# A change to a kernel

A Trainium2 kernel in raw Bass. Each change is traced through the code before it is run; then its result is given, and at the end why.

## The inputs

From the reference program:

~~~python
D_MODEL = 1024
BATCH = 1
SEQ = 256
DEPTH = 1
PLE_DIM = 256
D_POOL = 512
POOL_WINDOWS = (2, 4, 8, 16)
N_POOL_GROUPS = len(POOL_WINDOWS)
POOL_GROUP = D_POOL // N_POOL_GROUPS
D_ATTN = D_MODEL - D_POOL
N_HEADS = 8
HEAD_DIM = D_ATTN // N_HEADS
MOBA_BLOCK = 256
MOBA_TOPK = 3
Q_CHUNK = 32
NUM_BUCKETS = 32
MAX_DISTANCE = 128
D_FF = 2816
CONV_WIDTH = 3
EPS = 1e-6
D_IN = D_POOL + 3 * D_ATTN
DEPTH_2 = 2
CONV_WIDTH_2 = 512
CONV_K = 3
SWA_HEADS = 8
SWA_KV_HEADS = 2
SWA_HEAD_DIM = 64
WINDOW = 128
SWA_BLOCK = 128
GLA_HEADS = 4
GLA_DK = 64
GLA_DV = 128
GLA_GATE_RANK = 16
GLA_GATE_TAU = 16.0
GLA_CHUNK = 64
MLA_HEADS = 4
MLA_Q_RANK = 256
MLA_KV_RANK = 128
MLA_NOPE = 64
MLA_ROPE = 32
MLA_V = 128
MLA_BLOCK = 128
ROPE_THETA = 10000.0
D_FF_2 = ((-(-8 * D_MODEL // 3) + 255) // 256) * 256
ALPHA = (2.0 * DEPTH_2) ** 0.25
BETA = (8.0 * DEPTH_2) ** -0.25
LN_EPS = 1e-5
RMS_EPS = 1e-6
N_EVEN = (DEPTH_2 + 1) // 2
N_ODD = DEPTH_2 // 2
EVEN_IN = sum(EVEN_SPLITS)
def setup_inputs(seed=0):
    out = dict(first_inputs(seed))
    for name, value in second_inputs(seed + 1).items():
        if name != "x":
            out[name + "_2"] = value
    return out
def setup_inputs(seed=0):
    import zlib
    import numpy as np
    out = dict(_drawn_inputs(seed))
    spreads = {}
    factors = {'conv_b': 3.52,
     'ev_sinks_2': 8.0,
     'od_gla_w_gate_2': 3.902,
     'od_gla_b_gate_2': 8.0,
     'od_gla_norm_g_2': 8.0,
     'od_mla_q_norm_g_2': 8.0,
     'od_mla_kv_norm_g_2': 8.0}
    for name, (base, spread) in spreads.items():
        noise = np.random.default_rng([zlib.crc32(name.encode()), seed]).standard_normal(out[name].shape)
        drawn = base * np.exp(spread * noise) if base else spread * noise
        out[name] = __import__('jax').numpy.asarray(drawn.astype(out[name].dtype))
    for name, factor in factors.items():
        out[name] = (out[name] * factor).astype(out[name].dtype)
    return out
~~~

## The kernel

This version passes the check below. Parts that the changes do not touch are left out, as marked.

~~~python
from contextlib import ExitStack
import math
import numpy as np
import concourse.bass as bass
from concourse import mybir
F32 = mybir.dt.float32
F32R = mybir.dt.float32r
U8 = mybir.dt.uint8
ALU = mybir.AluOpType
ACT = mybir.ActivationFunctionType
AX_X = mybir.AxisListType.X
P = 128
SEQ = 256
D = 1024
NCH = D // P
PLE = 256
HEADS, DH = 8, 64
# ... lines 18 to 20 left out
RMS_EPS, LN_EPS = 1e-6, 1e-5
BUCKETS, MAX_DISTANCE = 32, 128
GLA_H, GLA_CHUNK, GLA_TAU = 4, 64, 16.0
MLA_H, MLA_QK = 4, 96
NEG, LOWEST = -1e30, -3e38
UNIT = 1024
SLOTS = 6
# ... lines 28 to 39 left out
def centred(u):
    for first in (U_EV_OUT, U_OD_OUT):
        if first <= u < first + 8:
            return True
    for first in (U_FFN2, U_FFN3):
# ... lines 45 to 57 left out
class Cursor:
# ... lines 59 to 65 left out
    def leave(self, turns):
        assert self.n - self.start == self.per, (self.n, self.start, self.per)
        self.n, self.turn = self.start + self.per * turns, None
class Chain:
    def __init__(self, eng, sem):
        self.eng, self.sem, self.count = eng, sem, Cursor()
    def done(self, ins):
        self.count.n += 1
        return ins.then_inc(self.sem, 1)
    def settle(self):
        self.eng.wait_ge(self.sem, self.count.at())
def build(nc, d, out):
    with ExitStack() as ctx:
        def sb(name, shape, dt=F32):
            return ctx.enter_context(nc.sbuf_tensor(name, shape, dt))
        def sem(name):
            return ctx.enter_context(nc.semaphore(name))
        raw = sb("raw", [P, SLOTS, UNIT])
        w_hi = sb("w_hi", [P, SLOTS, UNIT], F32R)
        w_lo = sb("w_lo", [P, SLOTS, UNIT], F32R)
# ... lines 86 to 89 left out
        mix_hi = sb("mix_hi", [P, NCH, SEQ], F32R)
        mix_lo = sb("mix_lo", [P, NCH, SEQ], F32R)
        y = sb("y", [P, NCH, SEQ])
        sq = sb("sq", [P, NCH, SEQ])
        proj = sb("proj", [P, 16, SEQ])
        vtok = sb("vtok", [P, 2, 512])
        rinv = sb("rinv", [P, 512])
# ... lines 97 to 102 stand in the diff
        pair_stat = sb("pair_stat", [P, 2, 16])
        work = sb("work", [P, 17, SEQ])
        row_mean = sb("row_mean", [P, SLOTS])
        shift_col = sb("shift_col", [P, 4])
        x_sum = sb("x_sum", [P, 4, SEQ])
        vec = sb("vec", [P, N_VEC])
        ident = sb("ident", [P, P])
# ... lines 110 to 119 left out
        ps = ctx.enter_context(nc.psum_tensor("ps", [P, 8, 512], F32))
# ... lines 121 to 129 left out
        h_hi, h_lo = mix_hi[:, 0:2, :], mix_lo[:, 0:2, :]
        p_hi, p_lo = mix_hi[:, 2:4, :], mix_lo[:, 2:4, :]
# ... lines 132 to 138 left out
        key_query = proj[:, 4:8, :].rearrange("p a t -> p (a t)")
        faded = [flat[:, 3072:4096], proj[:, 12:16, :].rearrange("p a t -> p (a t)")]
        wide = bias[:, :, :].rearrange("p a b -> p (a b)")
        mq = wide[:, 0:1024].rearrange("p (h t) -> p h t", h=4)
# ... lines 143 to 164 stand in the diff
        def chunk(b, c):
            return ps[:, b, c * SEQ:c * SEQ + SEQ]
        def acc(c):
            return chunk(c // 2, c % 2)
        def pair(t, i):
            return t[:, 2 * i:2 * i + 2, :]
        def bank2(b):
            return ps[:, b, :].rearrange("p (c t) -> p c t", c=2)
        def vcol(name, c, n=1):
            at = VEC[name] + c
            return vec[:, at:at + n]
        def fp(ap):
            return ap.bitcast(F32)
        def over(ap, n):
            return ap.unsqueeze(1).to_broadcast([ap.shape[0], n, ap.shape[1]])
# ... lines 180 to 189 left out
        def _(sp):
            sp.dma_start(vec[:], d["vec"]).then_inc(S["vec_loaded"], 16)
            sp.dma_start(pair(x, 0), pair(d["x"], 0)).then_inc(x_loaded[0], 16)
            sp.dma_start(raw[:, 0, :], d["stream"][0]).then_inc(raw_loaded[0], 16)
            for i in range(1, 4):
                sp.dma_start(pair(x, i), pair(d["x"], i)).then_inc(x_loaded[i], 16)
# ... lines 196 to 207 left out
            for i in range(4):
                sp.wait_ge(S["result_ready"], i + 1)
                sp.dma_start(pair(out, i), pair(x, i)).then_inc(S["out_stored"], 16)
            sp.wait_ge(S["out_stored"], 64)
# ... lines 212 to 215 left out
        def _(pool):
            own = Chain(pool, S["x_own"])
            def chained(ins):
                own.done(ins)
                own.settle()
            def inverse_root(i):
# ... lines 222 to 236 stand in the diff
            pool.memset(minus_half[:], -0.5).then_inc(S["pool_const"], 1)
            pool.memset(pad_b[:, :, 0:16], 0.0).then_inc(S["pool_const"], 1)
            pool.memset(pad_c[:, :, 0:16], 0.0).then_inc(S["pool_const"], 1)
            pool.memset(u_pad[:, :, 0:16], 0.0).then_inc(S["pool_const"], 1)
            inverse_root(0)
# ... lines 242 to 253 left out
            def sum_x(j=None):
# ... lines 255 to 258 left out
                pool.tensor_tensor(x_sum[:, 0, :], x_sum[:, 0, :], x_sum[:, 1, :], ALU.add).then_inc(S["x_summed"], 1)
# ... lines 260 to 264 left out
            def normed_x(gain, shift, layer, scaled, j):
                pool.wait_ge(S["rinv_copied"], scaled)
# ... lines 267 to 270 left out
                for c in range(NCH):
                    chunk_passed(j + 6 + c)
                    pool.tensor_scalar(x[:, c, :], sq[:, c, :], vcol(gain, layer * 8 + c),
                                       vcol(shift, layer * 8 + c), ALU.mult, ALU.add).then_inc(S["x_normed"], 1)
                norms[0] += 1
# ... lines 276 to 302 stand in the diff
            def take():
                pe.wait_ge(S["split_done"], unit.at(1))
                return unit.n % SLOTS
            def given(last):
                last.then_inc(S["units_done"], 1)
                unit.n += 1
            def three(o, wh, wl, xh, xl, start, stop, **kw):
                pe.matmul(o, wh, xh, start=start, stop=False, **kw)
                pe.matmul(o, wh, xl, start=False, stop=False, **kw)
                return pe.matmul(o, wl, xh, start=False, stop=stop, **kw)
            def first_chunks(o, p, operand, hi=op_hi, lo=op_lo):
                slots = (unit.n % SLOTS, (unit.n + 1) % SLOTS)
                for part in (((0,), (1,)) if operand == 0 else ((0, 1),)):
                    pe.wait_ge(S["split_done"], unit.at(part[-1] + 1))
                    for k in range(NCH):
                        if k % 2 == 0:
                            pe.wait_ge(S["norm_hi"], 4 * operand + k // 2 + 1)
                        w = slice(k * P, k * P + P)
                        for i in part:
                            s, dst = slots[i], (o, p)[i]
                            pe.matmul(dst, w_hi[:, s, w], hi[:, k, :], start=k == 0, stop=False)
                            pe.matmul(dst, w_lo[:, s, w], hi[:, k, :], start=False, stop=False)
                for k in range(NCH):
                    if k % 2 == 0:
                        pe.wait_ge(S["operand_ready"], 4 * operand + k // 2 + 1)
                    w = slice(k * P, k * P + P)
                    m = [pe.matmul(dst, w_hi[:, s, w], lo[:, k, :], start=False, stop=k == NCH - 1)
                         for dst, s in zip((o, p), slots)]
                for last in m:
                    given(last)
            def out_chunk(o, hi=op_hi, lo=op_lo):
                s = take()
                for k in range(NCH):
# ... lines 336 to 346 stand in the diff
                if half != 0:
                    given(m)
            def token_unit(n, xh, xl, k0, kn, last, s=None, col=0, banks=(4, 5)):
                s = take()
# ... lines 351 to 365 left out
            def token_means(b, cols):
                parts = [(col, w, src) for col, w, chunks in cols for src in chunks]
                for i, (col, w, src) in enumerate(parts):
                    src = src() if callable(src) else src
# ... lines 370 to 372 left out
                m.then_inc(S["stat_done"], 1)
            def square_mean(b):
                def src(c):
                    if c % 4 == 0:
                        sums[0] += 1
                        pe.wait_ge(S["sq_summed"], sums[0])
                    return sq[:, c, :]
                token_means(b, [(0, 0, [lambda c=c: src(c) for c in (0, 1, 4)])])
            sums = [0]
            def spread(places):
                spreads[0] += 1
                pe.wait_ge(S["tok_rinv_ready"], spreads[0])
                for i, (col, b, at) in enumerate(places):
                    m = pe.matmul(bank(b, at, P), tok_rinv[:, col:col + 1].to_broadcast([P, P]), ident[:],
# ... lines 387 to 395 stand in the diff
                    out_chunk(bank(4 + 2 * c, 0, n), hi, lo)
# ... lines 397 to 403 stand in the diff
                square_mean(0)
                out_chunk(bank(6, 0, n), hi, lo)
                spread([(0, 0, SEQ), (1, 0, SEQ + P)])
                out_chunk(bank(7, 0, n), hi, lo)
                pe.wait_ge(S["rinv_copied"], scaled)
                down(0, j + 1, first=True)
                up(0)
                down(1, j + 2)
                up(1)
                turns = NFF // 2 - 3
                with pe.Fori(0, turns) as i:
                    unit.enter(i, 6)
                    down(0, i * 2 + (j + 3))
                    up(0)
                    down(1, i * 2 + (j + 4))
                    up(1)
                    unit.leave(turns)
                down(0, j + NFF - 3)
                up(0)
                if shifted:
                    pe.wait_ge(S["h_ready"], j + NFF - 2)
                    mean_of_x(chunk(6, 0))
                down(1, j + NFF - 2)
                if shifted:
                    pe.wait_ge(S["x_mean_copied"], x_means[0])
                up(1)
                down(0, j + NFF - 1)
                down(1, j + NFF, last=True)
                hidden.n += NFF
# ... lines 433 to 440 left out
            def pair_turn(g, mixed):
                pe.wait_ge(S["pair_scaled"], g + 1)
                pe.wait_ge(S["mix_ready"], mixed)
# ... lines 444 to 447 left out
            def pair_values(g, v):
                pe.wait_ge(S["pair_copied"], g + 1)
                rows, t = (slice(0, 64), slice(64, 128)), pair_probT[:, g % 2]
                for e in range(2):
                    pe.matmul(ps[rows[e], 6, 384:512], v(e, 0), t[:, e, 0:P], start=True, stop=True, skip_group_check=True)
                for e in range(2):
                    pe.matmul(ps[rows[e], 7, 384:512], v(e, 0), t[:, e, P:SEQ], start=True, stop=False, skip_group_check=True)
                for e in range(2):
# ... lines 456 to 461 stand in the diff
            for c in range(12):
                if c >= 4:
                    pe.wait_ge(S["evac"], EV_IN + c - 3)
                if c == 0:
# ... lines 466 to 480 left out
            for i in range(4):
                if i == 3:
                    pe.wait_ge(S["evac"], EV_IN + 12)
                    moba_scores(0)
                token_unit(512, op_hi, op_lo, 2 * i, 2, i == 3, banks=(6, 7))
                if i == 1:
                    pe.wait_ge(S["late_loaded"], 16 * len(late_consts))
                    pe.wait_ge(S["pooled"], 1)
                    pe.wait_ge(S["evac"], EV_IN + 10)
                    for g in range(4):
# ... lines 491 to 531 stand in the diff
                if c == 0:
                    first_chunks(chunk(0, 0), chunk(1, 0), 3)
                elif c > 1:
                    out_chunk(chunk(c % 4, 0))
# ... lines 536 to 541 left out
            pe.wait_ge(S["evac"], EV_EVEN + 17)
            swa_scores(0)
            pe.wait_ge(S["evac"], EV_EVEN + 18)
# ... lines 545 to 551 left out
            pe.wait_ge(S["evac"], EV_EVEN + 19)
# ... lines 553 to 572 left out
            first, second = slice(0, 64), slice(64, 128)
# ... lines 574 to 698 left out
            def gla_filler(c, mixed, half=None):
                pe.wait_ge(S["mix_ready"], mixed)
# ... lines 701 to 716 left out
            pe.wait_ge(S["mix_ready"], 22)
            mla_values(1)
            mix_filler(5, 22)
            mix_filler(6, 24)
            mix_filler(7, 24)
# ... lines 722 to 728 stand in the diff
            own = Chain(act, S["act_step"])
            unit, split, head_count, hidden = (Cursor() for _ in range(4))
            def split_hi():
                s, turn = split.n % SLOTS, split.n // SLOTS
                act.wait_ge(raw_loaded[s], 16 * turn + 16 if split.turn is None else split.turn * 16 + (16 * turn + 16))
                if split.turn is not None or split.n >= SLOTS:
                    act.wait_ge(S["units_done"], split.at(1 - SLOTS))
                if centred(split.n):
                    own.done(act.activation(w_hi[:, s, :], raw[:, s, :], ACT.Copy, scale=-1.0 / D,
                                            accum_out=row_mean[:, s:s + 1]))
# ... lines 739 to 750 left out
            def acc_complete(b):
                if b < 3:
                    accs[0] += 1
                    act.wait_ge(S["acc_done"], accs[0])
                else:
                    unit_done()
# ... lines 757 to 762 stand in the diff
                    if gain is None:
                        m = act.activation(pair(op_hi, i), pair(src, i), ACT.Copy)
                    else:
# ... lines 766 to 772 stand in the diff
            def normed_operand(gain, shift, layer):
                accs[0] += 3
                act.wait_ge(S["units_done"], unit.at(-2))
                act.activation(op_hi_wide[:, :, SEQ:], vcol(shift, layer * 8, 8).unsqueeze(2).to_broadcast([P, NCH, 2]),
                               ACT.Copy).then_inc(S["shift_hi"], 1)
                for i in range(4):
                    act.wait_ge(S["z_ready"], ln[0] * 4 + i + 1)
                    for c in (2 * i, 2 * i + 1):
                        m = act.activation(op_hi[:, c, :], y[:, c, :], ACT.Copy, scale=vcol(gain, layer * 8 + c))
                    m.then_inc(S["norm_hi"], 1)
# ... lines 783 to 786 left out
            def copy_mean(n, b=6):
                act.wait_ge(S["x_mean"], n)
                act.activation(x_mean_sb, chunk(b, 0), ACT.Copy).then_inc(S["x_mean_copied"], 1)
            def copy_out(dst, src, func=ACT.Copy, scale=1.0):
                act.activation(dst, src, func, scale=scale).then_inc(S["evac"], 1)
# ... lines 792 to 802 left out
            def pair_copy(g):
# ... lines 804 to 806 left out
                act.activation(pair_probT[:, g % 2], ps[:, 6:8, 0:384], ACT.Copy).then_inc(S["pair_copied"], 1)
# ... lines 808 to 825 left out
            def feed_forward(convolve, late=0, mean=0):
                j0 = hidden.n
                def hidden_chunk(c, j):
                    for part in range(2):
                        step(ahead=not skip[0])
                        skip[0] -= skip[0] > 0
                    act.wait_ge(S["conv_done"], j + (j0 + 1))
                    if convolve:
                        m = act.activation(gate[:, c, :], conv[:, c, :], ACT.Gelu_apprx_tanh)
                    else:
                        m = act.activation(gate[:, c, :], gate_n[:, c, :], ACT.Silu, bias=shift_col[:, c:c + 1])
                    m.then_inc(S["gate_act"], 1)
                skip = [late]
                hidden_chunk(0, 0)
                hidden_chunk(1, 1)
                step()
                hidden_chunk(0, 2)
                step()
                hidden_chunk(1, 3)
                turns = NFF // 2 - 3
                per = sum(centred(split.n + i) for i in range(6))
                with act.Fori(0, turns) as i:
                    unit.enter(i, 6)
                    split.enter(i, 6)
                    own.count.enter(i, per)
                    step()
                    hidden_chunk(0, i * 2 + 4)
                    step()
                    hidden_chunk(1, i * 2 + 5)
                    unit.leave(turns)
                    split.leave(turns)
                    own.count.leave(turns)
                step()
                hidden_chunk(0, NFF - 2)
                if mean:
                    copy_mean(mean)
                step()
                hidden_chunk(1, NFF - 1)
                step(ahead=not late)
                step(ahead=not late)
                hidden.n = j0 + NFF
# ... lines 867 to 871 left out
            for i in range(4):
# ... lines 873 to 875 left out
                m.then_inc(S["norm_hi"], 1)
# ... lines 877 to 886 left out
                        act.dma_start(ap, d[name]).then_inc(S["late_loaded"], 16)
            v_units = unit.n
            def moba_values_ready():
                act.wait_ge(S["units_done"], v_units)
# ... lines 891 to 913 stand in the diff
                unit_done()
                copy_out(proj[:, c, :] if c < 16 else (swa_k, swa_v)[c - 16], chunk(c % 4, 0),
                         scale=DH ** -0.5 if 12 <= c < 16 else 1.0)
                if c == 9:
# ... lines 918 to 925 left out
            def fade(i):
# ... lines 927 to 929 left out
                act.activation(gee[:, i % 2, :], bank(6 + i % 2), ACT.Exp, scale=1.0 / GLA_TAU).then_inc(S["fade"], 1)
            for c in range(10):
# ... lines 932 to 939 left out
                if c == 4:
                    for i in range(4):
                        act.wait_ge(S["x_scaled"], i + 1)
                        for k in (2 * i, 2 * i + 1):
                            act.activation(x[:, k, :], sq[:, k, :], ACT.Identity, bias=vcol("ln_ffn_b", k),
                                           scale=vcol("ln_ffn_g", k)).then_inc(S["x_normed"], 1)
# ... lines 946 to 951 left out
                if c == 7:
                    for i in range(4):
                        act.wait_ge(S["x_normed"], 8 + 2 * i + 2)
                        act.activation(pair(mix_hi, i), pair(x, i), ACT.Copy).then_inc(S["vop_hi"], 1)
                if c == 8:
                    act.wait_ge(S["evac"], EV_ODD + 8)
                    own.done(act.activation(sq[:, 4:6, :], proj[:, 0:2, :], ACT.Square))
                    act.activation(sq[:, 6, :], proj[:, 3, :], ACT.Square).then_inc(S["mla_sq"], 1)
# ... lines 960 to 964 left out
            act.activation(op_hi[:, 4:7, :], y[:, 0:3, :], ACT.Copy).then_inc(S["mla_hi"], 1)
# ... lines 966 to 974 left out
            for b in range(2):
                m = act.activation(mq[0:64, 2 * b:2 * b + 2, :], ps[0:64, b, :].rearrange("p (c t) -> p c t", c=2), ACT.Copy,
                                   scale=MLA_QK ** -0.5)
            m.then_inc(S["mla_evac"], 1)
            act.wait_ge(S["evac"], EV_ODD + 10)
# ... lines 980 to 983 left out
            for a in range(2):
                act.activation(pair(sq, a), bank2(2 + a), ACT.Square).then_inc(S["gla_sq"], 1)
# ... lines 986 to 988 left out
            for i in range(2):
                step()
                unit_done()
                act.activation(proj[:, 10 + i, :], chunk(7 - i, 0), ACT.Silu).then_inc(S["gr_done"], 1)
# ... lines 993 to 1012 left out
            for i in range(4):
                act.wait_ge(S["z_ready"], ln[0] * 4 + i + 1)
                squares(i, pair(y, i))
            for i in range(4):
                act.wait_ge(S["scaled"], i + 1)
                for c in (2 * i, 2 * i + 1):
                    m = act.activation(x[:, c, :], sq[:, c, :], ACT.Identity, bias=vcol("ln_ffn_b", 8 + c))
                m.then_inc(S["result_ready"], 1)
            assert unit.n == UNITS and split.n == UNITS, (unit.n, split.n)
        @block.vector
        def _(dve):
            own = Chain(dve, S["dve_step"])
            unit, split, stats, hidden, head_count, ln = (Cursor() for _ in range(6))
            hi_n, means, acc_n = [0], [0], [0]
            def split_lo():
                s = split.n % SLOTS
                dve.wait_ge(S["split_hi_done"], split.at(1))
                if centred(split.n):
                    m = dve.scalar_tensor_tensor(w_lo[:, s, :], raw[:, s, :], row_mean[:, s:s + 1], fp(w_hi[:, s, :]),
                                                 ALU.add, ALU.subtract)
                else:
                    m = dve.tensor_tensor(w_lo[:, s, :], raw[:, s, :], fp(w_hi[:, s, :]), ALU.subtract)
# ... lines 1035 to 1042 left out
            def chained(ins):
                own.done(ins)
                own.settle()
            def acc_complete(b):
                if b < 3:
                    accs[0] += 1
                    dve.wait_ge(S["acc_done"], accs[0])
                else:
                    unit_done()
            accs = [0]
            def sum_squares(half):
                i = 2 * half
                sq_seen[0] += 2
                dve.wait_ge(S["sq_ready"], sq_seen[0])
                m = dve.tensor_tensor(pair(sq, i), pair(sq, i), pair(sq, i + 1), ALU.add)
                if half:
                    chained(m)
# ... lines 1060 to 1077 stand in the diff
                if callable(src):
                    for c in (2 * i, 2 * i + 1):
                        m = src(c)
# ... lines 1081 to 1116 stand in the diff
            def layer_norm(gain, shift, layer, final=False):
                k = ln.n
                ln.n += 1
                if not final:
# ... lines 1121 to 1125 left out
                for b in range(4):
                    acc_complete(b)
                    dve.scalar_tensor_tensor(pair(y, b), pair(x, b), ALPHA, bank2(b), ALU.mult, ALU.add
                                             ).then_inc(S["z_ready"], 1)
                if final:
# ... lines 1131 to 1136 left out
                    dve.wait_ge(S["spread_done"], stats.n)
# ... lines 1138 to 1148 left out
            def put_mix(c, n, src, to_hi=mix_hi, to_lo=mix_lo):
                hi, lo = to_hi[:, c:c + n, :], to_lo[:, c:c + n, :]
                chained(dve.tensor_copy(hi, src))
                dve.tensor_tensor(lo, src, fp(hi), ALU.subtract).then_inc(S["mix_ready"], n)
# ... lines 1153 to 1157 left out
            def pair_shift(g, tile, sink):
# ... lines 1159 to 1162 left out
                for b, cols in enumerate((slice(0, P), slice(P, 384))):
                    for e in range(2):
                        i = 2 * b + e
                        m = dve.tensor_tensor_reduce(pair_logit[:, r, e, cols], ps[:, 4 + e, cols], tile[:, e, cols], 1.0,
                                                     vcol("sinks", g % 4 + 4 * e) if sink else LOWEST, ALU.add, ALU.max,
                                                     accum_out=pair_stat[:, r, i:i + 1])
# ... lines 1169 to 1193 left out
            def pair_mix(g, turned):
# ... lines 1195 to 1197 left out
                src = ps[:, 6:8, 384:512][:, :, ::-1] if turned else ps[:, 6:8, 384:512]
                chained(dve.tensor_copy(hi, src))
                dve.tensor_tensor(lo, src, fp(hi), ALU.subtract).then_inc(S["mix_ready"], 1)
# ... lines 1201 to 1219 left out
                step()
            def copy_rinv(b):
                rinvs[0] += 1
                dve.wait_ge(S["spread_done"], stats.n)
# ... lines 1224 to 1231 stand in the diff
                copy_rinv(0)
            def split_p():
                dve.wait_ge(S["p_hi_done"], 1)
                dve.tensor_tensor(p_lo, pt[:], fp(p_hi), ALU.subtract).then_inc(S["p_split"], 1)
            def feed_forward(convolve, late=0):
                j0 = hidden.n
                skip = [late]
                def wcol(at, j):
                    return vec[:, bass.ds(j + (VEC["conv_w"] + at), 1)] if not isinstance(j, int) else \
                        vec[:, j + VEC["conv_w"] + at:j + VEC["conv_w"] + at + 1]
# ... lines 1242 to 1248 stand in the diff
                            skip[0] -= skip[0] > 0
                        if part == 0:
                            unit_done()
                            g = gate_n[:, c, :]
                            if convolve:
# ... lines 1254 to 1258 left out
                                dve.scalar_tensor_tensor(conv[:, c, 2:], g[:, 0:SEQ - 2], wcol(0, j), conv[:, c, 2:],
                                                         ALU.mult, ALU.add).then_inc(S["conv_done"], 1)
# ... lines 1261 to 1303 left out
            for i in range(4):
# ... lines 1305 to 1309 left out
                m.then_inc(S["operand_ready"], 1)
# ... lines 1311 to 1316 left out
            for c in range(16):
                step()
                if c == 0:
# ... lines 1320 to 1323 left out
                    dve.wait_ge(S["spread_done"], 1)
                    chained(dve.tensor_copy(rinv[:, 0:SEQ], chunk(6, 1)))
                if 4 <= c < 8:
# ... lines 1327 to 1329 left out
                    dve.scalar_tensor_tensor(q_out[:, :, ::-1], q_in, DH ** -0.5, q_rinv, ALU.mult, ALU.mult
                                             ).then_inc(S["evac"], 1)
                elif c < 12:
                    unit_done()
                    dve.tensor_tensor(u_pad[:, c, 16:] if c < 4 else proj[:, c, :], chunk(c % 4, 0), rinv[:, 0:SEQ],
                                      ALU.mult).then_inc(S["evac"], 1)
                if c == 5:
                    dve.wait_ge(S["evac"], EV_IN + 4)
# ... lines 1338 to 1354 left out
                if c == 14:
                    dve.wait_ge(S["pool_mixed"], 1)
                    for g in range(4):
                        src = chunk(g // 2, g % 2)
                        chained(dve.tensor_scalar(mix_hi[:, g, :], src, vcol("pool_scale", g), None, ALU.mult))
                        dve.scalar_tensor_tensor(mix_lo[:, g, :], src, vcol("pool_scale", g), fp(mix_hi[:, g, :]),
                                                 ALU.mult, ALU.subtract).then_inc(S["mix_ready"], 1)
# ... lines 1362 to 1376 stand in the diff
            for i in range(4):
                lo_piece(i, x)
            for c in range(18):
                step()
                if c == 12:
                    dve.wait_ge(S["evac"], EV_EVEN + 12)
# ... lines 1383 to 1498 left out
            turned, scale = sq[lo_q, 4:8, :], MLA_QK ** -0.5
# ... lines 1500 to 1602 left out
def constants():
# ... lines 1604 to 1606 left out
    half = BUCKETS // 2
# ... lines 1608 to 1658 left out
~~~

## The check

Each version is built for the chip and then run in the instruction-level simulator with its race detector on. The run must end, and the outputs must be finite and agree with the reference within bounds. A version can fail by a data race, a semaphore race, a deadlock, NaN or inf, wrong values, a read of memory that it has not written, or a refusal by the build. The simulator fills memory that was never written with NaN and refuses most reads of bytes that still belong to an earlier tile.

## Change 1, to the kernel above

~~~diff
--- before.py
+++ after.py
@@ -97,6 +97,9 @@
         tok_var = sb("tok_var", [P, 8])
         tok_rinv = sb("tok_rinv", [P, 8])
         tok_ffn = sb("tok_ffn", [P, 2])
+        row_sq = sb("row_sq", [P, 4])
+        row_var = sb("row_var", [P, 2])
+        row_root = sb("row_root", [P, 2])
         first = sb("first", [P, 1])
         minus_half = sb("minus_half", [P, 8])
         bias = sb("bias", [P, HEADS, 384])
@@ -143,22 +146,24 @@
         mk = wide[:, 1024:2048].rearrange("p (h t) -> p h t", h=4)
         mv = wide[:, 2048:3072].rearrange("p (t n) -> p t n", t=2)
         swa_k, swa_v = y[:, 0, :], y[:, 1, :]
+        y_tok = y[:, :, :].rearrange("p a b -> p (a b)").rearrange("p (t n) -> p t n", t=2)
         gla_o = proj[:, 12:16, :].rearrange("p (a c) t -> p a (c t)", a=2)
         names = """vec_loaded consts_loaded late_loaded pool_const table_ready table_copied table_stored bias_loaded
             pair_scored pair_read pair_shift pair_exp pair_scaled pair_turned pair_copied pair_summed v_turned
             split_hi_done split_done units_done sq_ready sq_summed mean_done
             stat_done var_ready tok_rinv_ready spread_done x_ready norm_hi operand_ready acc_free z_ready centred evac
+            row_sq_ready row_var_ready row_root_ready rows_dve rows_act rows_turned
             pooled pool_mixed mix_ready conv_done gate_act h_ready scaled
             p_hi_done p_split sig_done gate_z softplus_done gate_summed span_done fade faded faded_cleared
             level_done level_kept v_copied gla_out gla_sq gla_copied gla_normed gr_done
             mla_sq mla_normed rinv_ready mla_hi mla_split rope_done mla_evac
             shift_hi x_own x_scaled x_normed x_summed x_mean x_mean_copied x_centred vop_hi vop_lo
-            act_step dve_step result_ready acc_done pool_step rinv_copied out_stored""".split()
+            act_step dve_step result_ready acc_done rinv_copied out_stored""".split()
         S = {n: sem(n) for n in names}
         raw_loaded = [sem(f"raw_loaded_{s}") for s in range(SLOTS)]
         EV_IN, EV_EVEN, EV_ODD = 0, 14, 14 + 19
         x_loaded = [sem(f"x_loaded_{i}") for i in range(4)]
-        STATISTICS = (2, 2, 2, 2, 2, 2, 4, 8, 2, 2)
+        STATISTICS = (2, 2, 2, 2, 4, 8, 2, 2)
         x_mean_sb = x_sum[:, 1, :]
         def bank(b, a=0, n=512):
             return ps[:, b, a:a + n]
@@ -222,15 +227,12 @@
                 n = STATISTICS[i]
                 pool.wait_ge(S["var_ready"], i + 1)
                 m = pool.tensor_tensor(tok_rinv[:, 0:n], tok_var[:, 0:n], minus_half[:, 0:n], ALU.pow)
-                if i == 2:
-                    m.then_inc(S["pool_step"], 1)
-                    pool.wait_ge(S["pool_step"], 1)
-                    m = pool.tensor_copy(tok_ffn[:], tok_rinv[:, 0:2])
-                if i == 3:
-                    m.then_inc(S["pool_step"], 1)
-                    pool.wait_ge(S["pool_step"], 2)
-                    m = pool.tensor_tensor(tok_rinv[:, 0:2], tok_rinv[:, 0:2], tok_ffn[:], ALU.mult)
                 m.then_inc(S["tok_rinv_ready"], 1)
+            def row_roots(n):
+                for t in range(2):
+                    pool.wait_ge(S["row_var_ready"], 2 * n + t + 1)
+                    pool.tensor_tensor(row_root[:, t:t + 1], row_var[:, t:t + 1], minus_half[:, 0:1], ALU.pow
+                                       ).then_inc(S["row_root_ready"], 1)
             pool.memset(mean_w[:, 0, :], 1.0 / D).then_inc(S["pool_const"], 1)
             pool.memset(mean_w[:, 1, :], 1.0 / 256).then_inc(S["pool_const"], 1)
             pool.memset(mean_w[:, 2, :], 1.0 / 128).then_inc(S["pool_const"], 1)
@@ -276,27 +278,28 @@
                 pool.wait_ge(S["x_normed"], 8 * norms[0])
                 sum_x(j + 14)
             norms = [0]
-            for i in range(1, 4):
-                inverse_root(i)
+            row_roots(0)
+            inverse_root(1)
+            row_roots(1)
             pool.wait_ge(S["operand_ready"], 16)
             sum_x()
             centre_x(1)
-            inverse_root(4)
+            inverse_root(2)
             normed_x("ln_mix_g", "ln_mix_b", 0, 2, NFF)
             centre_x(2)
             pool.memset(faded[0], 0.0).then_inc(S["faded_cleared"], 1)
-            inverse_root(5)
+            inverse_root(3)
             norms[0] += 1
             pool.wait_ge(S["x_normed"], 8 * norms[0])
             sum_x()
-            inverse_root(6)
+            inverse_root(4)
             pool.wait_ge(S["vop_lo"], 4)
             centre_x(3)
-            inverse_root(7)
-            inverse_root(8)
+            inverse_root(5)
+            inverse_root(6)
             normed_x("ln_mix_g", "ln_mix_b", 1, 4, 2 * NFF)
             centre_x(4)
-            inverse_root(9)
+            inverse_root(7)
         @block.tensor
         def _(pe):
             unit, sq_count, hidden, head_count = Cursor(), Cursor(), Cursor(), Cursor()
@@ -336,11 +339,36 @@
                     w = slice(k * P, k * P + P)
                     m = three(o, w_hi[:, s, w], w_lo[:, s, w], hi[:, k, :], lo[:, k, :], k == 0, k == NCH - 1)
                 given(m)
-            def in_chunk(xh, xl, first, last, by_bank=True, half=None):
+            def row_chunk(xh, xl, first, last, half=None):
+                s = take()
+                for t in range(2) if half is None else (half,):
+                    a, b = xh[:, t * P:t * P + P], xl[:, t * P:t * P + P]
+                    for f in range(2):
+                        n = slice(f * 512, f * 512 + 512)
+                        pe.matmul(bank(2 * t + f), a, w_hi[:, s, n], start=first, stop=False)
+                        pe.matmul(bank(2 * t + f), a, w_lo[:, s, n], start=False, stop=False)
+                        m = pe.matmul(bank(2 * t + f), b, w_hi[:, s, n], start=False, stop=last)
+                        if last and t + f < 2:
+                            m.then_inc(S["acc_done"], 1)
+                if half != 0:
+                    given(m)
+            def turn_rows(n):
+                for f in range(2):
+                    for t in range(2):
+                        if f == 0 and t == 1:
+                            pe.wait_ge(S["rows_act"], n + 1)
+                        else:
+                            pe.wait_ge(S["rows_dve"], 3 * n + (1, 3)[f])
+                        for c in range(4 * f, 4 * f + 4):
+                            m = pe.transpose(ps[:, c // 2, c % 2 * SEQ + t * P:c % 2 * SEQ + t * P + P],
+                                             y_tok[:, t, c * P:c * P + P], ident[:])
+                            if t and c % 2:
+                                m.then_inc(S["rows_turned"], 1)
+            def in_chunk(xh, xl, first, last, by_bank=True, half=None, base=0):
                 s = take()
                 for c in range(NCH) if half is None else range(4 * half, 4 * half + 4):
                     w = slice(c * P, c * P + P)
-                    m = three(acc(c), w_hi[:, s, w], w_lo[:, s, w], xh, xl, first and c % 2 == 0, last,
+                    m = three(chunk(base + c // 2, c % 2), w_hi[:, s, w], w_lo[:, s, w], xh, xl, first and c % 2 == 0, last,
                               skip_group_check=True)
                     if last and by_bank and c in (1, 3, 5):
                         m.then_inc(S["acc_done"], 1)
@@ -387,9 +415,6 @@
                                   start=True, stop=True)
                 m.then_inc(S["spread_done"], 1)
             spreads = [0]
-            def mean_square(b):
-                square_mean(b)
-                spread([(0, b, SEQ), (1, b, SEQ + P)])
             def feed_forward(operand, free, scaled, shifted=True):
                 hi, lo, n = (op_hi_wide, op_lo_wide, SEQ + 2) if shifted else (op_hi, op_lo, SEQ)
                 def up(c):
@@ -397,7 +422,7 @@
                     out_chunk(bank(5 + 2 * c, 0, n), hi, lo)
                 def down(c, j, first=False, last=False):
                     pe.wait_ge(S["h_ready"], j)
-                    in_chunk(h_hi[:, c, :], h_lo[:, c, :], first, last)
+                    (in_chunk if shifted else row_chunk)(h_hi[:, c, :], h_lo[:, c, :], first, last)
                 j = hidden.n
                 first_chunks(bank(4, 0, n), bank(5, 0, n), operand, hi, lo)
                 pe.wait_ge(S[free[0]], free[1])
@@ -456,6 +481,9 @@
                     m = pe.matmul(ps[rows[e], 7, 384:512], v(e, 1), t[:, e, SEQ:384], start=False, stop=True,
                                   skip_group_check=True)
                 m.then_inc(S["pair_summed"], 1)
+            def row_filler(c, mixed, half=None):
+                pe.wait_ge(S["mix_ready"], mixed)
+                row_chunk(mix_hi[:, c, :], mix_lo[:, c, :], c == 0, c == 7, half=half)
             def mix_filler(c, mixed, half=None):
                 pe.wait_ge(S["mix_ready"], mixed)
                 in_chunk(mix_hi[:, c, :], mix_lo[:, c, :], c == 0, c == 7, half=half)
@@ -491,41 +519,41 @@
                         m = pe.matmul(chunk(g // 2, g % 2), wpool[:, g, :], proj[:, g, :], start=True, stop=True)
                     m.then_inc(S["pool_mixed"], 1)
             moba_scores(1)
-            mix_filler(0, 4)
+            row_filler(0, 4)
             pe.wait_ge(S["evac"], EV_IN + 14)
             pair_turn(0, 4)
             moba_scores(2)
-            mix_filler(1, 4)
+            row_filler(1, 4)
             moba_values(0)
-            mix_filler(2, 4)
+            row_filler(2, 4)
             pair_turn(1, 5)
             moba_scores(3)
-            mix_filler(3, 4)
+            row_filler(3, 4)
             moba_values(1)
-            mix_filler(4, 5, 0)
+            row_filler(4, 5, 0)
             pair_turn(2, 6)
-            mix_filler(4, 5, 1)
+            row_filler(4, 5, 1)
             moba_values(2)
-            mix_filler(5, 6)
+            row_filler(5, 6)
             pair_turn(3, 7)
-            mix_filler(6, 7, 0)
+            row_filler(6, 7, 0)
             moba_values(3)
-            mix_filler(6, 7, 1)
-            mix_filler(7, 8)
-            mean_square(7)
-            feed_forward(1, ("acc_free", 1), 1, shifted=False)
-            mean_square(7)
-            pe.wait_ge(S["acc_free"], 2)
+            row_filler(6, 7, 1)
+            row_filler(7, 8)
+            turn_rows(0)
+            feed_forward(1, ("x_ready", 4), 1, shifted=False)
             pe.wait_ge(S["p_split"], 1)
-            for c in range(2):
-                in_chunk(p_hi[:, c, :], p_lo[:, c, :], c == 0, c == 1, by_bank=False)
+            in_chunk(p_hi[:, 0, :], p_lo[:, 0, :], True, False, base=4)
+            turn_rows(1)
+            in_chunk(p_hi[:, 1, :], p_lo[:, 1, :], False, True, by_bank=False, base=4)
+            pe.wait_ge(S["x_ready"], 8)
             for c in range(NCH):
                 if c >= 4:
                     pe.wait_ge(S["sig_done"], c - 3)
                 if c == 0:
-                    first_chunks(chunk(5, 0), chunk(6, 0), 2)
+                    first_chunks(chunk(0, 0), chunk(1, 0), 2)
                 elif c > 1:
-                    out_chunk(chunk(4 + (c + 1) % 4, 0))
+                    out_chunk(chunk(c % 4, 0))
             for c in range(18):
                 if c >= 4:
                     pe.wait_ge(S["evac"], EV_EVEN + c - 3)
@@ -722,7 +750,8 @@
             pe.wait_ge(S["x_mean_copied"], 3)
             feed_forward(6, ("z_ready", 12), 4)
             pe.wait_ge(S["z_ready"], 16)
-            mean_square(7)
+            square_mean(7)
+            spread([(0, 7, SEQ), (1, 7, SEQ + P)])
             assert unit.n == UNITS
         @block.scalar
         def _(act):
@@ -757,6 +786,15 @@
             accs = [0]
             def squares(i, src):
                 act.activation(pair(sq, i), src, ACT.Square).then_inc(S["sq_ready"], 1)
+            def row_squares():
+                for b in range(4):
+                    acc_complete(b)
+                    act.activation(pair(sq, b), bank2(b), ACT.Square, scale=D ** -0.5, accum_out=row_sq[:, b:b + 1]
+                                   ).then_inc(S["row_sq_ready"], 1)
+            def scaled_row(n):
+                act.wait_ge(S["row_root_ready"], 2 * n + 2)
+                act.activation(y_tok[:, 1, 0:512], bank(2), ACT.Copy, scale=row_root[:, 1:2]
+                               ).then_inc(S["rows_act"], 1)
             def operand_hi(src, ready, gain=None):
                 for i in range(4):
                     act.wait_ge(S[ready], seen[ready] + i + 1)
@@ -766,7 +804,8 @@
                         for c in (2 * i, 2 * i + 1):
                             m = act.activation(op_hi[:, c, :], src[:, c, :], ACT.Copy, scale=vcol(gain, c))
                     m.then_inc(S["norm_hi"], 1)
-                    if gain is not None:
+                if gain is not None:
+                    for i in range(4):
                         squares(i, pair(src, i))
                 seen[ready] += 4
             seen = {"x_ready": 0}
@@ -891,23 +930,21 @@
                 for t in range(2):
                     copy_out(vtok[:, t, :], bank(6 + t), scale=tok_rinv[:, t:t + 1])
             pair_attention(0, moba_values_ready)
-            for b in range(4):
-                acc_complete(b)
-                squares(b, bank2(b))
+            row_squares()
+            scaled_row(0)
             operand_hi(x, "x_ready", gain="g_ffn_pre")
             act.wait_ge(S["late_loaded"], 16 * len(late_consts))
             act.activation(p_hi, pt[:], ACT.Copy).then_inc(S["p_hi_done"], 1)
             feed_forward(True)
-            for b in range(4):
-                acc_complete(b)
-                squares(b, bank2(b))
+            row_squares()
+            scaled_row(1)
             operand_hi(x, "x_ready")
             step()
             step()
             for c in range(NCH):
                 step()
                 unit_done()
-                act.activation(sq[:, c, :], chunk(4 + (c + 1) % 4, 0), ACT.Sigmoid).then_inc(S["sig_done"], 1)
+                act.activation(sq[:, c, :], chunk(c % 4, 0), ACT.Sigmoid).then_inc(S["sig_done"], 1)
             operand_hi(x, "x_ready")
             for c in range(18):
                 step()
@@ -1060,18 +1097,13 @@
                     m = dve.tensor_tensor(sq[:, 4, :], sq[:, 4, :], sq[:, 5, :], ALU.add)
                 m.then_inc(S["sq_summed"], 1)
             sq_seen = [0]
-            def hand_statistic(b, eps, deferred=False):
+            def hand_statistic(b, eps):
                 n = STATISTICS[stats.n]
                 stats.n += 1
                 dve.wait_ge(S["stat_done"], stats.n)
                 if stats.n > 1:
                     dve.wait_ge(S["tok_rinv_ready"], stats.n - 1)
-                mean = bank(b, 0, n)
-                if deferred:
-                    chained(dve.tensor_tensor(tok_var[:, 0:n], mean, tok_ffn[:], ALU.mult))
-                    chained(dve.tensor_tensor(tok_var[:, 0:n], tok_var[:, 0:n], tok_ffn[:], ALU.mult))
-                    mean = tok_var[:, 0:n]
-                dve.tensor_scalar(tok_var[:, 0:n], mean, eps, None, ALU.add).then_inc(S["var_ready"], 1)
+                dve.tensor_scalar(tok_var[:, 0:n], bank(b, 0, n), eps, None, ALU.add).then_inc(S["var_ready"], 1)
             def lo_piece(i, src):
                 hi_n[0] += 1
                 dve.wait_ge(S["norm_hi"], hi_n[0])
@@ -1081,36 +1113,30 @@
                 else:
                     m = dve.tensor_tensor(pair(op_lo, i), pair(src, i), fp(pair(op_hi, i)), ALU.subtract)
                 m.then_inc(S["operand_ready"], 1)
-            def with_lo(piece, src):
+            def post_norm(n, gain, eps, operand=None):
+                def variance(t):
+                    dve.wait_ge(S["row_sq_ready"], 4 * n + 2 * t + 2)
+                    dve.tensor_scalar(row_var[:, t:t + 1], row_sq[:, 2 * t:2 * t + 1], row_sq[:, 2 * t + 1:2 * t + 2],
+                                      eps(t), ALU.add, ALU.add).then_inc(S["row_var_ready"], 1)
+                def scaled_row(t, f):
+                    dve.wait_ge(S["row_root_ready"], 2 * n + t + 1)
+                    dve.tensor_scalar(y_tok[:, t, f * 512:f * 512 + 512], bank(2 * t + f), row_root[:, t:t + 1], None,
+                                      ALU.mult).then_inc(S["rows_dve"], 1)
+                variance(0)
+                variance(1)
+                scaled_row(0, 0)
+                scaled_row(0, 1)
+                scaled_row(1, 1)
                 for i in range(4):
-                    piece(i)
-                    if i:
-                        lo_piece(i - 1, src)
-                lo_piece(3, src)
-            def post_norm(gain, operand=None, deferred=False):
-                def leave(b):
-                    for c in (2 * b, 2 * b + 1):
-                        m = dve.tensor_scalar(y[:, c, :], acc(c), vcol(gain, c), None, ALU.mult)
-                    return m
-                accs[0] += 3
-                sum_squares(0)
-                own.done(leave(0))
-                sum_squares(1)
-                for b in (1, 2):
-                    own.done(leave(b))
-                hand_statistic(7, RMS_EPS, deferred)
-                leave(3).then_inc(S["acc_free"], 1)
-                acc_n[0] += 1
-                dve.wait_ge(S["acc_free"], acc_n[0])
-                dve.wait_ge(S["spread_done"], stats.n)
-                r = over(chunk(7, 1), 2)
-                def piece(i):
-                    chained(dve.tensor_tensor(pair(y, i), pair(y, i), r, ALU.mult))
-                    dve.tensor_tensor(pair(x, i), pair(x, i), pair(y, i), ALU.add).then_inc(S["x_ready"], 1)
+                    dve.wait_ge(S["rows_turned"], 4 * n + i + 1)
+                    for c in (2 * i, 2 * i + 1):
+                        m = dve.scalar_tensor_tensor(x[:, c, :], acc(c), vcol(gain, c), x[:, c, :], ALU.mult, ALU.add)
+                    m.then_inc(S["x_ready"], 1)
                 def rest_of_gained(c):
                     return dve.scalar_tensor_tensor(op_lo[:, c, :], x[:, c, :], vcol(operand, c), fp(op_hi[:, c, :]),
                                                     ALU.mult, ALU.subtract)
-                with_lo(piece, rest_of_gained if operand else x)
+                for i in range(4):
+                    lo_piece(i, rest_of_gained if operand else x)
                 if operand:
                     sum_squares(0)
                     sum_squares(1)
@@ -1224,8 +1250,10 @@
                 dve.tensor_copy(rinv[:, 0:SEQ], chunk(b, 1)).then_inc(S["rinv_copied"], 1)
                 dve.wait_ge(S["rinv_copied"], rinvs[0])
             rinvs = [0]
-            def operand_scale(eps, skip):
+            def operand_scale(eps, skip, convolve):
                 hand_statistic(0, eps)
+                if convolve:
+                    own.done(dve.tensor_scalar(tok_ffn[:], bank(0, 0, 2), eps, eps, ALU.add, ALU.mult))
                 for part in range(2):
                     step(ahead=not skip[0])
                     skip[0] -= skip[0] > 0
@@ -1242,7 +1270,7 @@
                 def hidden_chunk(c, j):
                     begins = isinstance(j, int) and j == 0
                     if begins:
-                        operand_scale(RMS_EPS if convolve else LN_EPS, skip)
+                        operand_scale(RMS_EPS if convolve else LN_EPS, skip, convolve)
                     for part in range(2):
                         if not begins:
                             step(ahead=not skip[0])
@@ -1362,15 +1390,16 @@
             dve.wait_ge(S["bias_loaded"], 32)
             pair_shift(0, bias[:, 0:2, :], False)
             pair_attention(0, lambda p: bias[:, 2 * p:2 * p + 2, :], turned=True)
-            post_norm("g_mix_post", operand="g_ffn_pre")
+            post_norm(0, "g_mix_post", lambda t: RMS_EPS, operand="g_ffn_pre")
             feed_forward(True)
-            post_norm("g_ffn_post", deferred=True)
+            own.settle()
+            post_norm(1, "g_ffn_post", lambda t: tok_ffn[:, t:t + 1])
             step()
             step()
             for c in range(NCH):
                 step()
                 dve.wait_ge(S["sig_done"], c + 1)
-                chained(dve.tensor_tensor(sq[:, c, :], sq[:, c, :], acc(c), ALU.mult))
+                chained(dve.tensor_tensor(sq[:, c, :], sq[:, c, :], chunk(4 + c // 2, c % 2), ALU.mult))
                 m = dve.tensor_tensor(x[:, c, :], x[:, c, :], sq[:, c, :], ALU.add)
                 if c % 2:
                     m.then_inc(S["x_ready"], 1)
~~~

### Trace

1. Hunks in order.
   - Buffers: adds `row_sq`, `row_var`, `row_root`, a few bytes per partition.
   - Names: adds `y_tok`, a token-major view of `y`, and six `row*` semaphores; drops `pool_step`. `STATISTICS` goes from ten entries to eight.
   - Pool: `inverse_root` loses its special cases, `row_roots(n)` is added, indices shift down.
   - PE: adds `row_chunk` (banks 0 to 3, tokens on partitions), `turn_rows` (transposes back into banks 0 to 3) and `base` in `in_chunk`. `mean_square` goes, and `down` picks `row_chunk` when not shifted.
   - PE sequence: `mix_filler` becomes `row_filler`. The p chunks go to banks 4 to 7, gate chunks to banks 0 to 3.
   - ACT: `row_squares` and `scaled_row` are added, `operand_hi` squares come after the copies, and sigmoid reads `chunk(c % 4, 0)`.
   - DVE: `hand_statistic` loses `deferred`, `post_norm` is rewritten without `accs[0] += 3`, and `operand_scale` writes `tok_ffn`.
   - DVE calls: the two `post_norm` calls and the multiply by `chunk(4 + c // 2, c % 2)`.

2. Statistics count. Old list (2,2,2,2,2,2,4,8,2,2); the two post-norm entries of value 2 go, leaving (2,2,2,2,4,8,2,2). Pool calls indices 0 to 7. The entries 4 and 8 move from 6 and 7 to 4 and 5, as the Pool calls do. This agrees.

3. `row_chunk` arithmetic. The stationary operand is `xh[:, t*P:t*P+P]`, 128 columns; the moving operand is `w_hi[:, s, n]`, 512 columns. The output `bank(2*t+f)` is 128 tokens by 512 channels, exactly one bank. Each bank gets its own `start=first`, so clearing one bank's bits does not touch another group. With `last`, `t + f < 2` holds for (0,0), (0,1), (1,0), giving three `acc_done` increments for banks 0, 1, 2; bank 3 ends with `given`. ACT's `acc_complete(b)` expects exactly that. Half 0 skips `given` and half 1 performs it, so the unit count stays one per unit.

4. Is the row mean square right? `row_squares` computes `Square` with `scale=D ** -0.5` and sums 512 values into `row_sq[:, b]`. `variance(t)` adds columns `2t` and `2t+1` plus eps: the mean over 1024 plus eps. For t=0 it waits `row_sq_ready >= 4n+2`, for t=1 `4n+4`. Pool waits `row_var_ready >= 2n+t+1`, and the consumers wait on `row_root_ready`. These writes all precede their reads.

5. Deferred FFN factor. With r² = 1/(v+eps), r/sqrt(r²m+eps) equals 1/sqrt(m+eps(v+eps)). `tok_ffn` is `(bank(0,0,2)+eps)*eps`, the needed term, and `own.settle()` orders its write before `variance`. Values hold.

6. ACT against DVE on PSUM banks. `row_root_ready >= 2n+1` implies squares of banks 0 and 1 are done, so DVE's `scaled_row(0,0)` and `(0,1)` do not meet ACT there. `scaled_row(1,1)` waits for `2n+2`, hence for all four squares; ACT's own `scaled_row` reads bank 2 alone. No collision between these two engines.

7. `turn_rows(0)` against the DVE reads. DVE's order is `scaled_row(0, 0)`, `(0, 1)`, `(1, 1)`, each followed by one `rows_dve` increment: value 1 means bank 0 has been read, value 2 bank 1, value 3 bank 3.
   PE, first trip f=0, t=0: `pe.wait_ge(S["rows_dve"], 3 * n + (1, 3)[f])` is `>= 1`. Then c runs 0, 1, 2, 3 with output `ps[:, c // 2, c % 2 * SEQ + t * P : ...]`:
   - c=0: bank 0, columns 0 to 127.
   - c=1: bank 0, columns 256 to 383.
   - c=2: bank 1, columns 0 to 127.
   - c=3: bank 1, columns 256 to 383.
   The source `y_tok[:, 0, 0:512]` is complete at value 1. Is the destination free?

8. Bank 1 is read by `scaled_row(0, 1)`: `dve.tensor_scalar(y_tok[:, 0, 512:1024], bank(1), ...)`, all 512 columns. Its completion is value 2, and PE waits only for value 1. The earlier PE waits give nothing later: `row_filler(7, 8)` waits `mix_ready` 8, which precedes `post_norm`. The `rows_act` wait comes only at t=1, after the bank 1 writes for t=0. So nothing orders the PE writes of c=2 and c=3 after the DVE read of bank 1.
   In time the two sit together: value 1 releases PE exactly as DVE moves to the 512-column read. The bytes overlap, and by the Trainium skill's PSUM page a TensorE write and a VectorE read of one bank and quadrant must not coincide; the hardware does not stall them. This is an unordered write after read on the same bytes.

9. The other trips. f=0, t=1 waits `rows_act >= 1`, but bank 1 is still not covered, since ACT's increment depends on `row_root_ready` and not on DVE's second copy. f=1, t=0 waits `rows_dve >= 3`, covering banks 1 and 3; bank 2 is covered by the earlier `rows_act`. Only bank 1 is exposed. `turn_rows(1)` waits `>= 4` where bank 1 needs 5, so it repeats.

10. `tok_ffn` read of bank 0. `hand_statistic(0, eps)` signals `var_ready`, then a second DVE instruction reads `bank(0, 0, 2)`. PE's `spread` writes bank 0 from column 256 after `tok_rinv_ready`, which depends only on the first read. The bytes differ, but the bank is shared and nothing orders the pair. This is a possible collision, later than step 8.

11. Removed `accs[0] += 3` in DVE. `acc_done` still rises by 3 in each row group, six in all. DVE's `layer_norm` calls `acc_complete(b)` with `accs` from 0, so as printed it waits for 1, 2, 3, already met. Lines 1121 to 1125 are left out and might add another wait. On the printed lines this is a further unordered read, again later.

12. Bank reuse for p and gate. `in_chunk(..., base=4)` writes banks 4 to 7 after the FFN's hidden chunks; `x_ready >= 8` precedes the gate chunks in banks 0 to 3, so the transposed rows are consumed first. DVE then reads `chunk(4 + c // 2, c % 2)`, matching where p was accumulated. Nothing here comes before step 8.

13. Weighing. No wait before `turn_rows(0)` lacks its increment, so the run reaches it. The first fault met is step 8: PE overwrites part of bank 1 on `rows_dve >= 1` while `scaled_row(0, 1)` has yet to finish reading it. It holds on every schedule, since no edge exists. Steps 10 and 11 are later and of the same class. The forecast is a data race reported on PSUM bank 1.

Verdict before the run: it fails with a data race (chance of passing: 4 in 100).

### Result

The version failed with a data race.

~~~text
PsumBankConflict: PSUM bank conflict (core 0): PE WRITE(ps) and the earlier DVE READ(ps) both use PSUM bank 1, partitions 0-31, and nothing orders them: the earlier instruction is DVE instruction #135 and engine PE is only synchronized with DVE instructions through #134.
Prior Instruction I-5986 : DVE TensorScalarPtr wait:S[row_root_ready]>=1 out=[dt.float32@y_set+512:[[2048, 128], [1, 512]]] in=[dt.float32@ps_set+512:[[4096, 128], [1, 512]], dt.float32@row_root_set:[[2, 128], [1, 1]]] op0=AluOpType.mult reverse0=False op1=AluOpType.bypass reverse1=False apply_transpose=False is_tensor_scalar_addr=False is_scalar_tensor_tensor=False is_tensor_tensor_scan=False negate_second_output=False  update:S[rows_dve]++1
Current Instruction I-878 :  PE Matmult out=[dt.float32@ps_set+512:[[4096, 128], [1, 128]]] in=[dt.float32@ident_set:[[128, 128], [1, 128]], dt.float32@y_set+256:[[2048, 128], [1, 128]]] start_tensor_calc=True stop_tensor_calc=True is_transpose=True tile_size=(128, 128) tile_position=(0, 0) 
~~~

## Trying a fix

Step 8 found it: PE I-878 writes bank 1 before DVE #135 (I-5986) finishes; PE is synchronized only through #134. PE needs `rows_dve` 2. The slips of steps 10 and 11 need mending too: the late `tok_ffn` read and DVE's dropped `accs` advance.

~~~diff
--- before.py
+++ after.py
@@ -359,5 +359,5 @@
                             pe.wait_ge(S["rows_act"], n + 1)
                         else:
-                            pe.wait_ge(S["rows_dve"], 3 * n + (1, 3)[f])
+                            pe.wait_ge(S["rows_dve"], 3 * n + (2, 3)[f])
                         for c in range(4 * f, 4 * f + 4):
                             m = pe.transpose(ps[:, c // 2, c % 2 * SEQ + t * P:c % 2 * SEQ + t * P + P],
@@ -1123,4 +1123,5 @@
                     dve.tensor_scalar(y_tok[:, t, f * 512:f * 512 + 512], bank(2 * t + f), row_root[:, t:t + 1], None,
                                       ALU.mult).then_inc(S["rows_dve"], 1)
+                accs[0] += 3
                 variance(0)
                 variance(1)
@@ -1252,7 +1253,8 @@
             rinvs = [0]
             def operand_scale(eps, skip, convolve):
+                if convolve:
+                    dve.wait_ge(S["stat_done"], stats.n + 1)
+                    chained(dve.tensor_scalar(tok_ffn[:], bank(0, 0, 2), eps, eps, ALU.add, ALU.mult))
                 hand_statistic(0, eps)
-                if convolve:
-                    own.done(dve.tensor_scalar(tok_ffn[:], bank(0, 0, 2), eps, eps, ALU.add, ALU.mult))
                 for part in range(2):
                     step(ahead=not skip[0])
~~~

Count 2 means both bank 0 and bank 1 have been read, and DVE reaches it without needing PE. Reading bank 0 for `tok_ffn` before `var_ready` orders it ahead of `spread`. Restoring `accs` makes `layer_norm` wait for 7 to 9, which `acc_done` reaches. The remaining risk is a split or wait in left-out lines, chiefly p unit 0 now standing before `turn_rows(1)`. Chance of passing: 83 in 100.

The patched version passed the check.

The run confirms the three hunks together, in the simulator and not on a chip; none was tested alone. The message says that nothing orders the two instructions, not that PE writes before the DVE read finishes. The patch cures the fault and gives up the overlap of bank 0's transposes with bank 1's copy; by the printed code a second wait before c=2 would keep it, which no run tried. "without needing PE" is too wide: `scaled_row` needs PE's `row_chunk`, but not the `turn_rows` call that waits for its count. "7 to 9" fits only the first of the four `layer_norm` calls that `z_ready` 16 implies, and it assumes that lines 1121 to 1125, left out, do not change `accs`.

## Why change 1 failed

The deciding rule is that a write to PSUM must be ordered after another engine's last read of the same bank and quadrant. Before the change `acc_free`, raised after the last bank was read, held PE off these banks. A chip could be harmed too: the Trainium skill's PSUM page says that a TensorE write and a VectorE read of one bank and quadrant at once are not arbitrated, raise an error and return wrong data. The transpose could also replace values not yet read.

The trace in hindsight. The forecast was right. Step 8 decided it, on the counts of step 7, and step 9 carries the same slip to `turn_rows(1)`.

The failing run settles step 8 only. The patched version also mends what steps 10 and 11 found, but no run shows either fault by itself. Step 11 rested partly on left-out lines of `layer_norm`, as it said. Step 13's claim that every earlier wait is met also leaned on lines left out; the message shows that PE reached the transpose.

To carry over. When a change makes one engine write PSUM banks that another engine reads, list for each wait the banks written before the next wait, and check that this wait or an earlier one covers the last read of each bank as well as the readiness of the source.
